# A change to a kernel

A Trainium2 kernel in raw Bass. Each change is traced through the code before it is run; then its result is given, and at the end why.

## The inputs

From the reference program:

~~~python
D_MODEL = 1024
BATCH = 1
SEQ = 256
DEPTH = 1
HEAD_DIM = 128
DSA_HEADS = 4
MOBA_HEADS = 4
IDX_HEADS = 8
IDX_DIM = 64
DSA_TOPK_MAX = 256
MOBA_BLOCK = 256
MOBA_TOPK = 3
D_FF = -(-8 * D_MODEL // 768) * 256
ROPE_THETA = 10000.0
EPS = 1e-6
NEG = -1e30
DSA_Q_BLOCK = 128
MOBA_Q_BLOCK = 32
DSA_W = DSA_HEADS * HEAD_DIM
MOBA_W = MOBA_HEADS * HEAD_DIM
IN_SIZES = (DSA_W, DSA_W, DSA_W, IDX_HEADS * IDX_DIM, IDX_DIM, IDX_HEADS,
            MOBA_W, MOBA_W, MOBA_W, D_MODEL, D_MODEL)
IN_W = sum(IN_SIZES)
N_MOD = 6
DEPTH_2 = 2
N_A_LAYERS = DEPTH_2 // 2
N_B_LAYERS = DEPTH_2 - N_A_LAYERS
D_FF_2 = 2816
CONV_WIDTH = 3
N_HEADS = 16
HEAD_DIM_2 = D_MODEL // N_HEADS
N_KV_GROUPS = 4
HEADS_PER_GROUP = N_HEADS // N_KV_GROUPS
CMP_BLOCK = 32
CMP_STRIDE = 16
CMP_HIDDEN = 4 * HEAD_DIM_2
SEL_BLOCK = 64
N_SELECT = 16
WINDOW = 512
N_BRANCH = 3
N_KV_SLOTS = 6
QUERY_CHUNK = 32
FORCE_SCORE = 1e9
MASK_SCORE = -1e30
_drawn_inputs = setup_inputs
def setup_inputs(seed=0):
    out = dict(first_inputs(seed))
    for name, value in second_inputs(seed + 1).items():
        if name != "x":
            out[name + "_2"] = value
    return out
def setup_inputs(seed=0):
    import zlib
    import numpy as np
    out = dict(_drawn_inputs(seed))
    spreads = {}
    factors = {'g_mix_norm': 3.996,
     'g_ffn_norm': 2.802,
     'g_q_dsa': 8.0,
     'g_k_dsa': 8.0,
     'g_q_moba': 8.0,
     'g_k_moba': 8.0,
     'ffn_norm_2': 4.331,
     'kv_norm_2': 8.0,
     'cmp_pos_2': 3.219,
     'cmp_b1_2': 61.434,
     'k_norm_2': 8.0,
     'q_norm_2': 8.0}
    for name, (base, spread) in spreads.items():
        noise = np.random.default_rng([zlib.crc32(name.encode()), seed]).standard_normal(out[name].shape)
        drawn = base * np.exp(spread * noise) if base else spread * noise
        out[name] = __import__('jax').numpy.asarray(drawn.astype(out[name].dtype))
    for name, factor in factors.items():
        out[name] = (out[name] * factor).astype(out[name].dtype)
    return out
~~~

## The kernel

This version passes the check below. Parts that the changes do not touch are left out, as marked.

~~~python
from contextlib import ExitStack
import numpy as np
import concourse.bass as bass
from concourse import mybir
ALU = mybir.AluOpType
ACT = mybir.ActivationFunctionType
F32 = mybir.dt.float32
F32R = mybir.dt.float32r
BF16 = mybir.dt.bfloat16
AX = mybir.AxisListType
P = 128
T = 256
TT = T // P
D = 1024
KT = D // P
FF = 2816
GC = 256
NJ = FF // GC
UNIT = 2048
RING = 3
EARLY = 6
HD = 128
# ... lines 23 to 25 left out
NQ, DH, NG = 16, 64, 4
CB, CS = 32, 16
NC = (T - CB) // CS + 1
# ... lines 29 to 33 left out
C_COSI, C_SINI, C_MASK, C_CM, C_CV, C_END = 768, 896, 1024, 1280, 1312, 1344
# ... lines 35 to 42 left out
        for tt in range(TT):
# ... lines 44 to 49 left out
    for tt in range(TT):
# ... lines 51 to 57 left out
def make_plan():
    plan, units = [], []
    def add(kind, **a):
        item = dict(a, kind=kind)
        plan.append(item)
        return item
    def lin(stage, chunk, parts, before_evac=()):
        for part in range(parts):
            add("lin", stage=stage, chunk=chunk, part=part, parts=parts, unit=len(units))
            units.append((stage, chunk, part))
        plan.extend(before_evac)
# ... lines 69 to 81 stand in the diff
        add("nq", pair=0)
        add("nmax", pair=0)
        for i in range(pairs + 4):
            if i < pairs:
# ... lines 86 to 105 left out
    def norm(n, plain):
        if plain:
            plan.extend(tgroup("norm", 4, norm=n))
            add("square")
        else:
            add("square")
            add("scale_x", norm=n)
            plan.extend(tgroup("normf", 4, norm=n))
# ... lines 114 to 125 left out
    def part(stage, chunk, number, parts, after=(), inside=()):
        subs = len(inside) if inside else 1
        for q in range(subs):
            add("lin", stage=stage, chunk=chunk, part=number, parts=parts, unit=len(units), sub=q, subs=subs)
            if inside:
                plan.extend(inside[q])
        units.append((stage, chunk, number))
        for a in after:
            plan.extend(a)
        add("then split", unit=len(units) - 1)
    def evac(stage, chunk=0):
        return [dict(kind="evac", stage=stage, chunk=chunk)]
# ... lines 138 to 173 left out
    inside = spread(steps, 4)
# ... lines 175 to 185 left out
    inside = spread(steps, 4)
# ... lines 187 to 196 left out
    part("bb", 1, 0, 1, [evac("bb", 0), mod_sum(11)])
    plan.extend(evac("bb", 1))
    add("mod_a", norm=1)
    plan.extend(tgroup("merged", 4))
# ... lines 201 to 213 stand in the diff
    part("cb", 1, 0, 2, [evac("cb", 0), conv[2]])
# ... lines 215 to 226 stand in the diff
    ffn(3, "f3", 6)
    add("xp", s=0)
    part("cm", 0, 0, 2)
# ... lines 230 to 235 left out
    plan.append(dict(kind="tp", stage="hc", g=0, c=1))
    add("cmp", s=1)
    plan.append(dict(kind="tp", stage="kc", g=0))
    norm(7, True)
    lin("qg", 0, 2)
    lin("gn", 0, 1)
# ... lines 242 to 251 stand in the diff
        while s <= upto and s < len(units):
            full.append(dict(kind="split", unit=s))
            s += 1
    for item in plan:
# ... lines 256 to 269 left out
    count = {}
    def number(key, n=1):
        count[key] = count.get(key, 0) + n
        return count[key] - n
    raw = []
    unit_raw, pair_after, pi_of = {}, {}, {}
    last_p = None
    for item in full:
# ... lines 278 to 282 left out
        if k == "mod":
            item["raw"] = len(raw)
            raw.append(("mod", item["m"], item["half"]))
        if k == "lin" and item["part"] == 0 and item.get("sub", 0) == 0:
            pi_of[item["stage"], item["chunk"]] = item["pi"] = number("pi")
# ... lines 288 to 295 stand in the diff
                item["rope"] = number("rope")
            if st in ("qb", "kb", "qa", "ka", "qg") or (st == "kv" and item["chunk"]):
                item["nq"] = number("nq")
# ... lines 299 to 310 left out
        if k == "ffn":
            item["tg"], item["hl"], item["gi"] = number("tg", NJ), number("hl", NJ), number("gi", NJ)
            for u in range(item["have"], min(item["unit"] + 3 * NJ + RING, len(units))):
                unit_raw[u] = len(raw)
# ... lines 315 to 321 stand in the diff
    find, made = {}, {}
    for item in full:
        k, st = item["kind"], item.get("stage")
# ... lines 325 to 335 left out
        if k == "lin":
            find["pi", st, item["chunk"]] = item["pi"]
            find["unit", st, item["chunk"]] = item["unit"]
        if k == "glu":
# ... lines 340 to 346 stand in the diff
    return full, units, raw, unit_raw, find, pair_after, freed
def turn(r):
    return (r - EARLY) // RING + 1
PAIRED = ("norm", "normf", "o", "merged")
def two_block_program(nc, A, out):
    plan, units, raws, unit_raw, find, pair_after, freed = make_plan()
# ... lines 353 to 358 left out
    plain = dict(ba=A["w_br_dsa"][0], bb=A["w_br_moba"][0], out1=A["w_out"][0], co=A["conv_w_out_2"][0],
                 kv=A["kv_w_2"], wo=A["nsa_w_o_2"][0])
    def unit_source(u):
        stage, c, part = units[u]
        ks = slice(4 * part, 4 * part + 4)
        if stage in in_at:
            if stage == "ki":
                return w_in[:, :, in_at["ki"]:in_at["ki"] + ID + IH], KT * (ID + IH)
            at = in_at[stage] + 512 * c
            return w_in[:, ks, at:at + 512], UNIT
        if stage in plain:
# ... lines 370 to 385 left out
    with ExitStack() as ctx:
# ... lines 387 to 389 left out
        def sem(name):
            if name not in sems:
                sems[name] = ctx.enter_context(nc.semaphore(name))
            return sems[name]
        raw = sb("raw_ring", [RING, UNIT])
        w_hi = sb("w_hi_ring", [RING, UNIT], F32R)
        w_lo = sb("w_lo_ring", [RING, UNIT], F32R)
        h_hi = sb("h_hi", [KT, T], F32R)
        h_lo = sb("h_lo", [KT, T], F32R)
        f_hi = sb("f_hi", [2, 2, T], F32R)
        f_lo = sb("f_lo", [2, 2, T], F32R)
# ... lines 401 to 404 left out
        glu_s = sb("glu_s", [TT, GC])
        glu_a = sb("glu_a", [TT, GC])
# ... lines 407 to 413 left out
        rstd = sb("rstd", [TT])
        qss = sb("qss", [TT, 8])
        qr = sb("qr", [TT, 8])
        half = sb("half", [16])
# ... lines 418 to 426 left out
        arena = sb("arena", [arena_size])
# ... lines 428 to 510 left out
        bank = [ctx.enter_context(nc.psum_tensor(f"bank{b}", [P, 512], F32)) for b in range(8)]
# ... lines 512 to 515 left out
        def wait_group(eng, tg):
            eng.wait_ge(sem(f"t_free{tg % 2}"), tg // 2 + 1)
# ... lines 518 to 522 left out
        def wait_product(eng, stage, chunk):
            eng.wait_ge(sem("unit_used"), find["unit", stage, chunk] + 1)
# ... lines 525 to 550 left out
        def _(sp):
# ... lines 552 to 569 left out
            while r < len(raws):
# ... lines 571 to 578 left out
                                sp.wait_ge(sem("raw_done"), raws[rr - RING][1] + 1 + i * 6)
# ... lines 580 to 588 left out
                if r < EARLY:
# ... lines 590 to 592 left out
                    if r == 2:
                        r1 = [A["g_mix_norm"], A["g_ffn_norm"], A["ffn_norm_2"], A["mix_norm_2"], A["kv_norm_2"], A["conv_w_2"], A["cmp_pos_2"]]
                        at = 0
# ... lines 596 to 613 left out
                sp.wait_ge(sem("x_ready"), 4 * 8)
# ... lines 615 to 617 left out
        def _(pool):
# ... lines 619 to 631 left out
            for item in plan:
# ... lines 633 to 646 left out
                if k == "evac" and item["stage"] == "qg":
                    pool.wait_ge(sem("qss_ready"), item["nq"] + 1)
                    c = item["chunk"]
                    inverse_root(rqn[:, :, 8 * c:8 * c + 8], qss[:, :, :], DH, -DH ** -0.5, "qr_ready")
# ... lines 651 to 657 stand in the diff
                    pool.dma_start(w2, A["cmp_w2_2"].rearrange("s (k p) d -> p s k d", p=P)).then_inc(sem("small_full"), 16)
                    pool.dma_start(b1r[0:1], A["cmp_b1_2"].rearrange("(o s) n -> o s n", o=1)).then_inc(sem("small_full"), 16)
                    pool.memset(v_bd, 0.0)
                    pool.memset(pc, 0.0)
                    pool.memset(hc_p, 0.0).then_inc(sem("zeros_ready"), 1)
# ... lines 663 to 668 stand in the diff
                if gate is not None:
                    act.wait_ge(sem("unit_used"), gate)
                words = unit_size(u)
                act.activation(w_hi[:, u % RING, 0:words], raw[:, r % RING, 0:words], ACT.Copy)\
                   .then_inc(sem("hi_ready"), 1)
            for item in plan:
                k = item["kind"]
                if k == "init":
# ... lines 677 to 681 left out
                    act.dma_start(b_row[0:1, :], A["b_mod"][0:1, 2 * D:3 * D]).then_inc(sem("b_row_full"), 16)
# ... lines 683 to 686 left out
                if k == "square":
# ... lines 688 to 691 left out
                        act.wait_ge(sem("x_ready"), 4 * xu[n])
                        act.wait_ge(sem("rstd_ready"), n)
# ... lines 694 to 699 stand in the diff
                    if st in PAIRED or st in ("qi", "qb", "kb", "qa", "ka", "ki", "kvt", "qn", "hc", "kc", "pc", "mrow") or \
                            (st == "p" and item["it"] % 2 == 0) or (st == "pn" and item["c"] % 2 == 0):
                        act.wait_ge(sem("t_done"), tg + 1)
                    free = sem(f"t_free{tg % 2}")
                    if st == "norm":
                        col = {2: 16, 3: 48, 4: 24, 5: 64, 6: 32, 7: 56, 8: 40}[item["norm"]]
                        for kk in range(2):
                            ins = act.activation(h_hi[:, 2 * g + kk, :], b[:, kk * T:(kk + 1) * T], ACT.Copy,
                                                 scale=cols1[:, col + 2 * g + kk:col + 2 * g + kk + 1])
                        ins.then_inc(sem("hi_t"), 1)
                    elif st == "normf":
# ... lines 711 to 713 left out
                        for kk in range(2):
                            c = 2 * g + kk
                            ins = act.activation(hf[:, kk, T * (g % 2):T * (g % 2) + T], b[:, kk * T:(kk + 1) * T], ACT.Identity,
                                                 scale=mod_s[:, n, c:c + 1], bias=modc[:, n, c:c + 1])
                        ins.then_inc(sem("hi_t"), 1)
                    elif st in ("o", "merged"):
                        kt = 2 * g
                        act.activation(h_hi[:, kt:kt + 2, :].rearrange("p a b -> p (a b)"), b[:, :], ACT.Copy)\
                           .then_inc(sem("hi_t"), 1)
                    elif st in ("qb", "kb", "qa", "ka"):
                        dst = (q_t if st[0] == "q" else k_t)[:, 2 * g:2 * g + 2, :].rearrange("p a b -> p (a b)")
                        act.activation(dst, b[:, :], ACT.Copy).then_inc(free, 1)
                    elif st == "mrow":
                        if item["of"] >= 2:
                            act.wait_ge(sem("t_done"), find["sum of", item["of"] - 2] + 1)
                        act.activation(acc[:, item["of"] % 2, :], b[:, :], ACT.Copy).then_inc(free, 1)
# ... lines 730 to 830 left out
                            act.wait_ge(sem("t_done"), find["tg", "qn", (0, 1)] + 1)
# ... lines 832 to 847 left out
                        act.wait_ge(sem("t_done"), find["tg", "p", it - 2] + 1)
# ... lines 849 to 862 left out
                if k == "nexp":
                    step, half_ = divmod(item["pair"], 2)
# ... lines 865 to 868 left out
                        act.wait_ge(sem("t_done"), find["tg", "step", step - 2] + 1)
                    for j in (2 * half_, 2 * half_ + 1):
                        for br in range(2):
                            h, c = 4 * g + j, 16 + 8 * step + 2 * j + br
                            ins = act.activation(p_n[:, step % 2, 2 * j + br, 0:n], bank[j][:, br * n:br * n + n], ACT.Exp,
                                                 scale=rqp[:, qt, h:h + 1], bias=mn[:, c:c + 1], accum_out=sm[:, c:c + 1])
# ... lines 875 to 881 left out
                if k == "xp":
                    act.wait_ge(sem("xp_full"), item["s"] + 1)
                    act.activation(xp_hi[:, :, :].rearrange("p a b -> p (a b)"), xpf.rearrange("p a b -> p (a b)"),
                                   ACT.Copy).then_inc(sem("xp_hi_ready"), 1)
                if k == "glu":
                    if item["j"] == 0:
                        act.wait_ge(sem("rstd_ready"), 4)
                    act.wait_ge(sem("unit_used"), item["unit"] + 2)
                    for tt in range(TT):
                        act.activation(glu_s[:, tt, :], bank[tt][:, 0:GC], ACT.Copy, scale=rstd[:, tt:tt + 1])\
                           .then_inc(sem("sg_ready"), 1)
                    act.wait_ge(sem("t_done"), item["tg"] + 1)
                    act.activation(v_t[:, 2 * item["j"]:2 * item["j"] + 2, 2:2 + T],
                                   bank[6 + item["tg"] % 2][:, :].rearrange("p (a t) -> p a t", a=2), ACT.Copy)\
                       .then_inc(sem(f"t_free{item['tg'] % 2}"), 1)
                if k == "ffn":
                    f = item["f"]
                    if f:
                        act.wait_ge(sem("rstd_ready"), item["norm"] + 1)
                    def step(jb, i=None):
                        two = lambda a: 0 if i is None else a * 2 * i
                        def next_split(q):
                            u = item["unit"] + (2 + 3 * (jb - 1) if jb else 0) + q + RING
                            if u >= len(units) or u < item["have"]:
                                return
                            split_at(u)
                        def split_at(u):
                            act.wait_ge(sem(f"raw_full{unit_raw[u] % RING}"), 32 * turn(unit_raw[u]) + two(32))
                            act.wait_ge(sem("unit_used"), u - RING + 1 + two(3))
# ... lines 911 to 948 stand in the diff
                dve.tensor_tensor(w_lo[:, u % RING, 0:words], raw[:, r % RING, 0:words],
                                  w_hi[:, u % RING, 0:words].bitcast(F32), ALU.subtract).then_inc(sem("raw_done"), 1)
            def rope(dst, src, cos, sin, heads, w, done=None):
# ... lines 952 to 961 left out
                tick.step(ins) if done is None else ins.then_inc(sem(done), 1)
            def update(tt, nb, src, how):
                xv = x[:, tt, 512 * nb:512 * nb + 512]
                if how == "half":
                    ins = dve.scalar_tensor_tensor(xv, src, 0.5, xv, ALU.mult, ALU.add)
                elif how == "one":
                    ins = dve.tensor_tensor(xv, src, xv, ALU.add)
                else:
                    g = gt[:, how, 512 * nb:512 * nb + 512]
                    tmp = rope_a if updates[0] % 2 else rope_b
                    if updates[0] >= 2:
                        dve.wait_ge(sem("x_ready"), updates[0] - 1)
                    tick.step(dve.tensor_tensor(tmp, src, g, ALU.mult))
                    ins = dve.tensor_tensor(xv, tmp, xv, ALU.add)
                ins.then_inc(sem("x_ready"), 1)
                updates[0] += 1
            for item in plan:
# ... lines 979 to 1005 left out
                        dve.wait_ge(sem("t_done"), tg + 1)
# ... lines 1007 to 1015 left out
                        dve.wait_ge(sem("hi_t"), item["hl"] + 1)
# ... lines 1017 to 1034 left out
                        dve.wait_ge(sem("t_done"), tg + 1)
# ... lines 1036 to 1043 left out
                        dve.wait_ge(sem("t_done"), tg + 1)
                        dve.tensor_copy(pt_s[:, item["it"] % 2, 0:n], b[:, 0:n]).then_inc(free, 1)
                    if st == "pn" and item["c"] % 2:
                        dve.wait_ge(sem("t_done"), tg + 1)
# ... lines 1048 to 1050 left out
                if k == "conv":
                    wait_group(dve, find["glu tg"])
                    wait_group(dve, find["glu tg"] - 1)
                    dve.wait_ge(sem("v_t_ready"), 1)
                    for kt in (2 * item["g"], 2 * item["g"] + 1):
                        cw = [cols1[:, 72 + 8 * w + kt:73 + 8 * w + kt] for w in range(3)]
                        cv = cv_t[:, kt, :]
# ... lines 1058 to 1060 left out
                if k == "evac":
                    st, c, pi = item["stage"], item["chunk"], item["pi"]
                    b = [bank[2 * (pi % 2) + tt] for tt in range(TT)]
                    free = sem(f"pair_free{pi % 2}")
                    if st in ("ba", "bb"):
# ... lines 1066 to 1069 left out
                        for tt in range(TT):
# ... lines 1071 to 1075 left out
                            else:
                                tick.step(dve.tensor_tensor(v, b[tt][:, :], v, ALU.mult))
                                ins = dve.tensor_tensor(sig[:, tt, 0, 512 * c:512 * c + 512],
# ... lines 1079 to 1086 stand in the diff
                        if item["nq"] == 0:
                            dve.wait_ge(sem("gains_full"), 16 * 4)
                            dve.wait_ge(sem("tables_full"), 16)
# ... lines 1090 to 1103 left out
                        dve.wait_ge(sem("t_done"), find["tg", before, 1] + 1)
# ... lines 1105 to 1130 left out
                            dve.wait_ge(sem("small_full"), 16 * 4)
# ... lines 1132 to 1138 left out
                            dve.wait_ge(sem("t_done"), find["tg", "kvt", (1, 1)] + 1)
# ... lines 1140 to 1161 left out
                        dve.scalar_tensor_tensor(sc, rl[:, hh, 0:n], wi[:, item["tt"], h:h + 1], prev, ALU.mult, ALU.add)\
# ... lines 1163 to 1190 left out
                    dve.tensor_scalar(o1[:, tt, at:at + HD], bank[6 + find["tg", "p", it] % 2][:, T:T + HD], rc[:, it:it + 1], None, ALU.mult)\
# ... lines 1192 to 1251 left out
                        dve.wait_ge(sem("t_done"), find["tg", "pc", (0, 0)] + 1)
# ... lines 1253 to 1298 left out
                if k == "glu":
                    gi = item["gi"]
                    if item["j"] == 0:
                        dve.memset(v_t[:, :, 0:2], 0.0).then_inc(sem("v_t_ready"), 1)
                    for tt in range(TT):
                        dve.wait_ge(sem("sg_ready"), 2 * gi + tt + 1)
                        dve.scalar_tensor_tensor(glu_a[:, tt, :], bank[tt][:, GC:2 * GC], rstd[:, tt:tt + 1], glu_s[:, tt, :],
                                                 ALU.mult, ALU.mult).then_inc(sem("act_ready"), 1)
                if k == "ffn":
                    f = item["f"]
                    def step(jb, i=None):
                        two = lambda a: 0 if i is None else a * 2 * i
                        def next_lo(q):
                            u = item["unit"] + (2 + 3 * (jb - 1) if jb else 0) + q + RING
# ... lines 1313 to 1367 stand in the diff
                    wv = [r_[:, u % RING, 512 * kk:512 * kk + 512] for r_ in (w_hi, w_lo)]
                    for tt in range(TT):
# ... lines 1370 to 1375 stand in the diff
                for tt in range(TT):
                    pe.wait_ge(sem("act_ready"), 2 * gi + tt + 1 + two(2))
                    for kk in range(2):
                        ins = pe.transpose(bank[6 + tg % 2][:, kk * T + tt * P:kk * T + (tt + 1) * P],
                                           glu_a[:, tt, kk * P:(kk + 1) * P], ident)
                ins.then_inc(sem("t_done"), 1)
            for item in plan:
# ... lines 1383 to 1390 left out
                if k == "lin":
                    st, c, part, u, pi = item["stage"], item["chunk"], item["part"], item["unit"], item["pi"]
                    sub, subs = item.get("sub", 0), item.get("subs", 1)
                    pe.wait_ge(sem("raw_done"), u + 1)
                    b = [bank[2 * (pi % 2) + tt] for tt in range(TT)]
                    if part == 0 and sub == 0:
                        if item["pair_before"]:
                            pe.wait_ge(sem(f"pair_free{pi % 2}"), item["pair_before"])
                        if st == "wo":
                            pe.wait_ge(sem("nexp_done"), 2 * len(NSA_STEPS))
                    if st == "cm":
                        pe.wait_ge(sem("xp_ready"), c + 1)
                        if part == 0:
                            pe.wait_ge(sem("small_full"), 16 * 4)
# ... lines 1405 to 1409 left out
                        ins.then_inc(sem("unit_used"), 1)
                        continue
                    n = {"ki": 72, "gn": 48}.get(st, 512)
                    k0 = {"ba": 0, "bb": 4}.get(st, 4 * part)
# ... lines 1414 to 1433 stand in the diff
                    wait_bank(pe, tg)
                    if "outputs" in item:
                        pe.wait_ge(sem("o_ready"), item["outputs"])
# ... lines 1437 to 1461 left out
                    elif st in ("norm", "normf", "o", "merged"):
                        if st == "norm":
                            pe.wait_ge(sem("x_ready"), 4 * xu[item["norm"]] - (2 if g < 2 else 0))
# ... lines 1465 to 1475 left out
                        for kk in range(2):
                            for tt in range(TT):
                                at = (2 * g + kk) * P
                                ins = pe.transpose(b[:, kk * T + tt * P:kk * T + (tt + 1) * P], src[:, tt, at:at + P], ident)
                    elif st in ("qb", "kb", "qa", "ka", "qi"):
                        pe.wait_ge(sem("rope_done"), ("qi", "qb", "kb", "qa", "ka").index(st) + 1)
                        for kk in range(2):
                            for tt in range(TT):
                                at = (2 * g + kk) * P
# ... lines 1485 to 1489 left out
                    elif st == "cb":
                        wait_pair(pe, find["pi", "cb", g // 2])
                        for kk in range(2):
                            for tt in range(TT):
                                at = (2 * g + kk) * P
# ... lines 1495 to 1533 left out
                    ins.then_inc(sem("t_done"), 1)
# ... lines 1535 to 1597 left out
                if k == "nq":
                    step, half_ = divmod(item["pair"], 2)
# ... lines 1600 to 1612 left out
                if k == "nv":
# ... lines 1614 to 1624 left out
                    for n_, (br, kt) in enumerate(units_):
                        wait_group(pe, last - len(units_) + 1 + n_)
                        pt = pt_n[:, (unit0 + n_) % 8, :].rearrange("p (m e q) -> p m e q", m=2, e=2)
                        for e in range(2):
                            pe.matmul(b[64 * e:64 * e + 64, 0:T].rearrange("p (m q) -> p m q", m=2), vn_s[:, br, kt, DH * g:DH * g + DH],
                                      pt[:, :, e, :], start=n_ == 0, stop=False)
# ... lines 1631 to 1641 stand in the diff
                    f = item["f"]
# ... lines 1643 to 1676 stand in the diff
                        step(j)
# ... lines 1678 to 1685 stand in the diff
        "cmp_b1_2", "cmp_w2_2", "k_norm_2", "nsa_w_qg_2", "q_norm_2", "nsa_w_o_2"]
def kernel(**inputs):
# ... lines 1688 to 1698 left out
    args["const"] = nc.dram_tensor("const_dram", (P, C_END), F32, kind="ExternalInput").ap()
# ... lines 1700 to 1703 left out
~~~

## The check

Each version is built for the chip and then run in the instruction-level simulator with its race detector on. The run must end, and the outputs must be finite and agree with the reference within bounds. A version can fail by a data race, a semaphore race, a deadlock, NaN or inf, wrong values, a read of memory that it has not written, or a refusal by the build. The simulator fills memory that was never written with NaN and refuses most reads of bytes that still belong to an earlier tile.

## Change 1, to the kernel above

~~~diff
--- before.py
+++ after.py
@@ -69,13 +69,38 @@
         add("evac", stage=stage, chunk=chunk)
     def tgroup(stage, n, **a):
         return [dict(a, kind="tp", stage=stage, g=g) for g in range(n)]
-    def ffn(f, stage, norm):
-        add("ffn", f=f, stage=stage, norm=norm, unit=len(units))
+    def ffn(f, stage, norm, then=None, begun=False):
+        body = add("ffn", f=f, stage=stage, norm=norm, unit=len(units) - (2 if begun else 0), begun=begun)
         for j in range(NJ + 1):
-            if j < NJ:
+            if j < NJ and not (begun and j == 0):
                 units.extend([(stage, j, 0), (stage, j, 1)])
             if j > 0:
                 units.append((stage + "_d", j - 1, 0))
+        for q in range(4):
+            if q == 3 and then:
+                plan.extend(tgroup("norm", 2, norm=then))
+            add("dn", of=body, q=q)
+    def norm_rest(n):
+        plan.extend(tgroup("norm", 4, norm=n)[2:])
+        add("square")
+    def begin_glu(stage, norm):
+        u = len(units)
+        units.extend([(stage, 0, 0), (stage, 0, 1)])
+        add("gu", unit=u, sub=0)
+        norm_rest(norm)
+        add("gu", unit=u, sub=1)
+    def lin_out(stage, then):
+        lin(stage, 0, 2)
+        add("lin", stage=stage, chunk=1, part=0, parts=2, unit=len(units))
+        units.append((stage, 1, 0))
+        u = len(units)
+        units.append((stage, 1, 1))
+        add("lin", stage=stage, chunk=1, part=1, parts=2, unit=u, sub=0, subs=2, by_tt=True)
+        add("evac", stage=stage, chunk=1, tt=0)
+        plan.extend(tgroup("norm", 2, norm=then))
+        add("lin", stage=stage, chunk=1, part=1, parts=2, unit=u, sub=1, subs=2, by_tt=True)
+        add("evac", stage=stage, chunk=1, tt=1)
+        add("then split", unit=u)
     def nsa_attention():
         pairs, unit = 2 * len(NSA_STEPS), 0
         add("nsa")
@@ -201,13 +226,14 @@
     for c in range(2):
         lin("out1", c, 2)
     norm(1, False)
-    ffn(0, "f0", 1)
-    norm(2, True)
-    ffn(1, "f1", 2)
-    norm(3, True)
+    ffn(0, "f0", 1, then=2)
+    begin_glu("f1", 2)
+    ffn(1, "f1", 2, then=3, begun=True)
+    begin_glu("cv", 3)
     for j in range(4):
-        add("glu", j=j, unit=len(units))
-        units.extend([("cv", j, 0), ("cv", j, 1)])
+        add("glu", j=j, unit=len(units) - (0 if j else 2))
+        if j:
+            units.extend([("cv", j, 0), ("cv", j, 1)])
     conv = [[dict(kind="conv", g=g)] for g in range(4)]
     part("cb", 0, 0, 2, [conv[0]])
     part("cb", 0, 1, 2, [conv[1]])
@@ -215,12 +241,13 @@
     part("cb", 1, 1, 2, [conv[3]])
     plan.extend(evac("cb", 1))
     plan.extend(tgroup("cb", 4))
-    for c in range(2):
-        lin("co", c, 2)
-    norm(4, True)
-    ffn(2, "f2", 4)
-    norm(5, True)
-    for c in range(3):
+    lin_out("co", 4)
+    begin_glu("f2", 4)
+    ffn(2, "f2", 4, then=5, begun=True)
+    part("kv", 0, 0, 2, inside=[tgroup("norm", 4, norm=5)[2:] + [dict(kind="square")], []])
+    part("kv", 0, 1, 2)
+    plan.extend(evac("kv", 0))
+    for c in range(1, 3):
         lin("kv", c, 2, before_evac=[dict(kind="tp", stage="kvt", g=g, c=c - 1) for g in range([0, 4, 2][c])])
     norm(6, True)
     plan.extend([dict(kind="tp", stage="kvt", g=g, c=2) for g in range(2)])
@@ -242,10 +269,9 @@
     lin("qg", 1, 2, before_evac=tgroup("qn", 2, c=0))
     plan.extend(tgroup("qn", 2, c=1))
     nsa_attention()
-    for c in range(2):
-        lin("wo", c, 2)
-    norm(8, True)
-    ffn(4, "f4", 8)
+    lin_out("wo", 8)
+    begin_glu("f4", 8)
+    ffn(4, "f4", 8, begun=True)
     full, s = [], 0
     def split(upto):
         nonlocal s
@@ -288,8 +314,12 @@
             item["pair_before"] = count.get(f"pair{item['pi'] % 2}", 0)
         elif k in ("lin", "evac"):
             item["pi"] = pi_of[item["stage"], item["chunk"]]
+        if k == "lin" and item.get("by_tt") and item["sub"] == 0:
+            item["half"] = number("half")
         if k == "evac":
             st = item["stage"]
+            if item.get("tt") == 0:
+                item["half"] = count["half"] - 1
             if st not in ("out1", "co", "wo"):
                 pair_after[item["pi"]] = number(f"pair{item['pi'] % 2}") + 1
             if st in ("qi", "qb", "kb", "qa", "ka"):
@@ -315,7 +345,7 @@
                 raw.append(("unit", u))
         if k == "glu":
             item["tg"], item["gi"] = number("tg"), number("gi")
-        if k in ("ffn", "glu", "nsa"):
+        if k in ("gu", "ffn", "glu", "nsa"):
             item["pairs_before"] = [count.get(f"pair{q}", 0) for q in range(2)]
         if k in ("qk", "sm", "pv") or (k == "tp" and item["stage"] == "p"):
             item["it"] = number("it " + k)
@@ -340,7 +370,7 @@
             find["glu tg"] = item["tg"]
         if k == "mod":
             find["raw", item["m"], item["half"]] = item["raw"]
-        if k in ("lin", "ffn", "glu"):
+        if k in ("lin", "gu", "ffn", "glu"):
             item["need"] = made
     freed = [("raw_done", r[1] + 1) if r[0] == "unit" else
              ("mod_used", find["of", r[1]] + 1) if r[2] == 0 else ("t_done", find["tg", "mrow", r[1]] + 1) for r in raw]
@@ -651,7 +681,7 @@
                 if k == "cmp" and item["s"] == 0:
                     pool.wait_ge(sem("qss_ready"), item["nq"] + 1)
                     inverse_root(qr[0:60, 0, 0:1], qss[0:60, 0, 0:1], DH, 1.0, "qr_ready")
-                if k == "lin" and item["stage"] == "kv" and item["chunk"] == 0 and item["part"] == 0:
+                if k == "lin" and item["stage"] == "kv" and item["chunk"] == 0 and item["part"] == 0 and item["sub"] == 0:
                     pool.wait_ge(sem("x_ready"), 4 * xu[5])
                     pool.dma_start(kgb[:, 0:3, :], A["k_norm_2"].rearrange("(o a) b -> o a b", o=1).to_broadcast([P, 3, DH])).then_inc(sem("small_full"), 16)
                     pool.dma_start(kgb[:, 3, :], A["q_norm_2"].to_broadcast([P, DH])).then_inc(sem("small_full"), 16)
@@ -663,6 +693,7 @@
         @block.scalar
         def _(act):
             tick = Tick(act, "act_tick")
+            after_norm = []
             act.dma_start(x[:, :, :], A["x"][0].rearrange("(t p) d -> p t d", p=P)).then_inc(sem("x_full"), 16)
             def split(u, r, gate):
                 act.wait_ge(sem(f"raw_full{r % RING}"), 32 * turn(r))
@@ -694,6 +725,9 @@
                     for tt in range(TT):
                         ins = act.activation(junk[:, :], x[:, tt, :], ACT.Square, accum_out=ss[:, tt:tt + 1])
                         tick.step(ins) if tt < TT - 1 else ins.then_inc(sem("ss_ready"), 1)
+                if k in ("square", "xp") and after_norm:
+                    u = after_norm.pop()
+                    split(u, unit_raw[u], u - RING + 1)
                 if k == "tp":
                     st, tg, g = item["stage"], item["tg"], item["g"]
                     b = bank[6 + tg % 2]
@@ -911,38 +945,34 @@
                             act.activation(w_hi[:, u % RING, :], raw[:, unit_raw[u] % RING, :], ACT.Copy)\
                                .then_inc(sem("hi_ready"), 1)
                         qs = [0, 1, 2] if jb else [0, 1]
-                        if jb < NJ:
-                            next_split(0)
-                            act.wait_ge(sem("unit_used"), item["unit"] + 3 * jb + (1 if jb else 2) + two(3))
-                            for tt in range(TT):
-                                act.activation(glu_s[:, tt, :], bank[tt][:, 0:GC], ACT.Silu,
-                                               scale=rstd[:, tt:tt + 1] if f else 1.0).then_inc(sem("sg_ready"), 1)
-                            if jb < NJ - 1:
-                                for q in qs[1:]:
-                                    next_split(q)
-                            tg = item["tg"] + jb
-                            act.wait_ge(sem("t_done"), tg + 1 + two(1))
-                            act.activation(f_hi[:, jb % 2, :, :].rearrange("p a b -> p (a b)"), bank[6 + tg % 2][:, :],
-                                           ACT.Copy).then_inc(sem("hi_t"), 1)
-                            if jb == NJ - 1:
-                                for q in qs[1:]:
-                                    next_split(q)
-                        else:
-                            u = item["unit"] + 3 * NJ - 1 + RING
-                            if u < len(units):
-                                split_at(u)
+                        next_split(0)
+                        act.wait_ge(sem("unit_used"), item["unit"] + 3 * jb + (1 if jb else 2) + two(3))
+                        for tt in range(TT):
+                            act.activation(glu_s[:, tt, :], bank[tt][:, 0:GC], ACT.Silu,
+                                           scale=rstd[:, tt:tt + 1] if f else 1.0).then_inc(sem("sg_ready"), 1)
+                        for q in qs[1:] if jb < NJ - 1 else [1]:
+                            next_split(q)
+                        tg = item["tg"] + jb
+                        act.wait_ge(sem("t_done"), tg + 1 + two(1))
+                        act.activation(f_hi[:, jb % 2, :, :].rearrange("p a b -> p (a b)"), bank[6 + tg % 2][:, :],
+                                       ACT.Copy).then_inc(sem("hi_t"), 1)
+                        if jb == NJ - 1:
+                            next_split(2)
                     first, turns = ffn_loop()
                     for j in range(first):
                         step(j)
                     with act.Fori(0, turns) as i:
                         for h in range(2):
                             step(first + h, i)
-                    for j in range(first + 2 * turns, NJ + 1):
+                    for j in range(first + 2 * turns, NJ):
                         step(j)
+                    u = item["unit"] + 3 * NJ - 1 + RING
+                    if u < len(units):
+                        after_norm.append(u)
         @block.vector
         def _(dve):
             tick = Tick(dve, "dve_tick")
-            updates, after_norm = [0], []
+            updates, after_norm, after_update = [0], [], []
             def lo_split(u, r, two=lambda a: 0):
                 dve.wait_ge(sem("hi_ready"), u + 1 + two(3))
                 words = unit_size(u)
@@ -1079,8 +1109,11 @@
                                                         sig[:, tt, 0, 512 * c:512 * c + 512], v, ALU.add)
                                 ins.then_inc(free, 1) if tt else tick(ins)
                     elif st in ("out1", "co", "wo"):
-                        wait_product(dve, st, c)
-                        for tt in range(TT):
+                        for tt in range(TT) if "tt" not in item else [item["tt"]]:
+                            if item.get("tt") == 0:
+                                dve.wait_ge(sem("half_done"), item["half"] + 1)
+                            else:
+                                wait_product(dve, st, c)
                             update(tt, c, b[tt][:, :], 0 if st == "out1" else "one")
                     elif st in ("qb", "kb", "qa", "ka"):
                         gi = ("qa", "ka", "qb", "kb").index(st)
@@ -1313,55 +1346,54 @@
                             if u >= len(units) or u < item["have"]:
                                 return
                             lo_split(u, unit_raw[u], two)
-                        if jb < NJ:
-                            next_lo(0)
-                            for tt in range(TT):
-                                dve.wait_ge(sem("sg_ready"), 2 * (item["gi"] + jb) + tt + 1 + two(2))
-                                dve.scalar_tensor_tensor(glu_a[:, tt, :], bank[tt][:, GC:2 * GC], rstd[:, tt:tt + 1] if f else 1.0,
-                                                         glu_s[:, tt, :], ALU.mult, ALU.mult).then_inc(sem("act_ready"), 1)
-                            if jb < NJ - 1:
-                                for q in ([1, 2] if jb else [1]):
-                                    next_lo(q)
-                            tg = item["tg"] + jb
-                            dve.wait_ge(sem("hi_t"), item["hl"] + jb + 1 + two(1))
-                            dve.tensor_tensor(f_lo[:, jb % 2, :, :].rearrange("p a b -> p (a b)"), bank[6 + tg % 2][:, :],
-                                              f_hi[:, jb % 2, :, :].rearrange("p a b -> p (a b)").bitcast(F32), ALU.subtract)\
-                               .then_inc(sem(f"t_free{tg % 2}"), 1)
-                            if jb == NJ - 1:
-                                for q in (1, 2):
-                                    next_lo(q)
-                        else:
-                            for nb in range(2):
-                                for tt in range(TT):
-                                    if 2 * nb + tt < 3:
-                                        dve.wait_ge(sem("d_done"), 3 * f + 2 * nb + tt + 1)
-                                    else:
-                                        dve.wait_ge(sem("unit_used"), item["unit"] + 3 * NJ)
-                                    update(tt, nb, bank[2 + 2 * tt + nb][:, :], "half" if f else 1)
+                        next_lo(0)
+                        for tt in range(TT):
+                            dve.wait_ge(sem("sg_ready"), 2 * (item["gi"] + jb) + tt + 1 + two(2))
+                            dve.scalar_tensor_tensor(glu_a[:, tt, :], bank[tt][:, GC:2 * GC], rstd[:, tt:tt + 1] if f else 1.0,
+                                                     glu_s[:, tt, :], ALU.mult, ALU.mult).then_inc(sem("act_ready"), 1)
+                        for q in [1, 2] if 0 < jb < NJ - 1 else [1]:
+                            next_lo(q)
+                        tg = item["tg"] + jb
+                        dve.wait_ge(sem("hi_t"), item["hl"] + jb + 1 + two(1))
+                        dve.tensor_tensor(f_lo[:, jb % 2, :, :].rearrange("p a b -> p (a b)"), bank[6 + tg % 2][:, :],
+                                          f_hi[:, jb % 2, :, :].rearrange("p a b -> p (a b)").bitcast(F32), ALU.subtract)\
+                           .then_inc(sem(f"t_free{tg % 2}"), 1)
                     first, turns = ffn_loop()
                     for j in range(first):
                         step(j)
                     with dve.Fori(0, turns) as i:
                         for h in range(2):
                             step(first + h, i)
-                    for j in range(first + 2 * turns, NJ + 1):
+                    for j in range(first + 2 * turns, NJ):
                         step(j)
                     u = item["unit"] + 3 * NJ - 1 + RING
                     if u < len(units):
+                        after_update.append(u - 1)
                         after_norm.append(u)
+                if k == "dn":
+                    body, q = item["of"], item["q"]
+                    nb, tt = divmod(q, 2)
+                    if q < 3:
+                        dve.wait_ge(sem("d_done"), 3 * body["f"] + q + 1)
+                    else:
+                        dve.wait_ge(sem("unit_used"), body["unit"] + 3 * NJ)
+                    update(tt, nb, bank[2 + 2 * tt + nb][:, :], "half" if body["f"] else 1)
+                    if q == 3 and after_update:
+                        u = after_update.pop()
+                        lo_split(u, unit_raw[u])
         @block.tensor
         def _(pe):
-            def free_pairs(item):
-                for q, n in enumerate(item["pairs_before"]):
-                    if n:
-                        pe.wait_ge(sem(f"pair_free{q}"), n)
+            def free_pairs(item, pairs=(0, 1)):
+                for q in pairs:
+                    if item["pairs_before"][q]:
+                        pe.wait_ge(sem(f"pair_free{q}"), item["pairs_before"][q])
             def three(dst, hi, lo, whi, wlo, start, stop):
                 pe.matmul(dst, hi, whi, start=start, stop=False)
                 pe.matmul(dst, hi, wlo, start=False, stop=False)
                 return pe.matmul(dst, lo, whi, start=False, stop=stop)
-            def glu_unit(u, half_, need=None, two=lambda a: 0):
+            def glu_unit(u, half_, need=None, two=lambda a: 0, kks=range(4)):
                 pe.wait_ge(sem("raw_done"), u + 1 + two(3))
-                for kk in range(4):
+                for kk in kks:
                     kt = 4 * half_ + kk
                     if need is not None and kt % 2 == 0:
                         wait_group(pe, need[str(kt)])
@@ -1370,6 +1402,10 @@
                         ins = three(bank[tt][:, :], h_hi[:, kt, tt * P:(tt + 1) * P], h_lo[:, kt, tt * P:(tt + 1) * P],
                                     wv[0], wv[1], kt == 0, kt == KT - 1)
                 return ins
+            def down_product(u, fb, kk, nb, tt, start, stop):
+                at = D * kk + 512 * nb
+                return three(bank[2 + 2 * tt + nb][:, :], f_hi[:, fb, kk, tt * P:(tt + 1) * P], f_lo[:, fb, kk, tt * P:(tt + 1) * P],
+                             w_hi[:, u % RING, at:at + 512], w_lo[:, u % RING, at:at + 512], start, stop)
             def glu_transposes(tg, gi, two=lambda a: 0, one=0):
                 if tg >= 2:
                     pe.wait_ge(sem(f"t_free{tg % 2}"), tg // 2 + one)
@@ -1414,20 +1450,22 @@
                     kts = range(KT) if n < 512 else range(k0, k0 + 4)
                     single = st in ("ki", "gn", "ba", "bb")
                     for q, kt in enumerate(kts):
-                        if q * subs // len(kts) != sub:
+                        if "by_tt" not in item and q * subs // len(kts) != sub:
                             continue
                         if kt % 2 == 0 and st == "wo":
                             pe.wait_ge(sem("nout_done"), kt + 2)
                         elif kt % 2 == 0:
                             wait_group(pe, item["need"][str(kt)])
                         wv = [r_[:, u % RING, n * q:n * q + n] for r_ in (w_hi, w_lo)]
-                        for tt in range(TT):
+                        for tt in range(TT) if "by_tt" not in item else [sub]:
                             first_ = q == 0 and (single or part == 0)
                             last_ = q == len(kts) - 1 and (single or part == 1)
                             ins = three(b[tt][:, 0:n], h_hi[:, kt, tt * P:(tt + 1) * P], h_lo[:, kt, tt * P:(tt + 1) * P],
                                         wv[0], wv[1], first_, last_)
                     if sub == subs - 1:
                         ins.then_inc(sem("unit_used"), 1)
+                    elif "by_tt" in item:
+                        ins.then_inc(sem("half_done"), 1)
                 if k == "tp":
                     st, tg, g = item["stage"], item["tg"], item["g"]
                     b = bank[6 + tg % 2]
@@ -1631,11 +1669,17 @@
                     for m in range(2):
                         ins = pe.matmul(b[:, m * P:(m + 1) * P], v_bd[:, g, m * P:(m + 1) * P], pc_t[:, qt, g, :], start=False, stop=m == 1)
                     ins.then_inc(sem("nv_done"), 1)
+                if k == "gu":
+                    kks = range(2 * item["sub"], 2 * item["sub"] + 2)
+                    if item["sub"] == 0:
+                        free_pairs(item, (0,))
+                    ins = glu_unit(item["unit"], 0, item["need"], kks=kks)
+                    if item["sub"]:
+                        ins.then_inc(sem("unit_used"), 1)
                 if k == "glu":
                     u, gi = item["unit"], item["gi"]
-                    if item["j"] == 0:
-                        free_pairs(item)
-                    glu_unit(u, 0, item["need"] if item["j"] == 0 else None).then_inc(sem("unit_used"), 1)
+                    if item["j"]:
+                        glu_unit(u, 0).then_inc(sem("unit_used"), 1)
                     glu_unit(u + 1, 1, item["need"] if item["j"] == 0 else None).then_inc(sem("unit_used"), 1)
                     glu_transposes(item["tg"], gi)
                 if k == "ffn":
@@ -1643,34 +1687,22 @@
                     def step(jb, i=None):
                         two = lambda a: 0 if i is None else a * 2 * i
                         u = item["unit"] + (2 + 3 * (jb - 1) if jb else 0)
-                        if jb < NJ:
-                            need = item["need"] if jb == 0 else None
+                        need = item["need"] if jb == 0 else None
+                        if jb or not item["begun"]:
                             glu_unit(u, 0, need, two).then_inc(sem("unit_used"), 1)
-                            glu_unit(u + 1, 1, need, two).then_inc(sem("unit_used"), 1)
-                            u += 2
+                        glu_unit(u + 1, 1, need, two).then_inc(sem("unit_used"), 1)
+                        u += 2
                         if jb > 0:
                             tg = item["tg"] + jb - 1
                             pe.wait_ge(sem("raw_done"), u + 1 + two(3))
                             pe.wait_ge(sem(f"t_free{tg % 2}"), tg // 2 + 1 + (0 if i is None else i))
                             fb = (jb - 1) % 2
-                            order = [(nb, tt) for nb in range(2) for tt in range(TT)] if jb == NJ else \
-                                    [(nb, tt) for tt in range(TT) for nb in range(2)]
-                            if jb == NJ:
-                                for n_, (nb, tt) in enumerate(order):
-                                    for kk in range(2):
-                                        ins = three(bank[2 + 2 * tt + nb][:, :], f_hi[:, fb, kk, tt * P:(tt + 1) * P], f_lo[:, fb, kk, tt * P:(tt + 1) * P],
-                                                    w_hi[:, u % RING, D * kk + 512 * nb:D * kk + 512 * nb + 512],
-                                                    w_lo[:, u % RING, D * kk + 512 * nb:D * kk + 512 * nb + 512], False, kk == 1)
-                                    ins.then_inc(sem("d_done" if n_ < 3 else "unit_used"), 1)
-                            else:
-                                for kk in range(2):
-                                    for nb, tt in order:
-                                        ins = three(bank[2 + 2 * tt + nb][:, :], f_hi[:, fb, kk, tt * P:(tt + 1) * P], f_lo[:, fb, kk, tt * P:(tt + 1) * P],
-                                                    w_hi[:, u % RING, D * kk + 512 * nb:D * kk + 512 * nb + 512],
-                                                    w_lo[:, u % RING, D * kk + 512 * nb:D * kk + 512 * nb + 512], jb == 1 and kk == 0, False)
-                                ins.then_inc(sem("unit_used"), 1)
-                        if jb < NJ:
-                            glu_transposes(item["tg"] + jb, item["gi"] + jb, two, 0 if i is None else i)
+                            for kk in range(2):
+                                for tt in range(TT):
+                                    for nb in range(2):
+                                        ins = down_product(u, fb, kk, nb, tt, jb == 1 and kk == 0, False)
+                            ins.then_inc(sem("unit_used"), 1)
+                        glu_transposes(item["tg"] + jb, item["gi"] + jb, two, 0 if i is None else i)
                     free_pairs(item)
                     first, turns = ffn_loop()
                     for j in range(first):
@@ -1678,8 +1710,18 @@
                     with pe.Fori(0, turns) as i:
                         for h in range(2):
                             step(first + h, i)
-                    for j in range(first + 2 * turns, NJ + 1):
+                    for j in range(first + 2 * turns, NJ):
                         step(j)
+                if k == "dn":
+                    body, q = item["of"], item["q"]
+                    u, tg = body["unit"] + 3 * NJ - 1, body["tg"] + NJ - 1
+                    nb, tt = divmod(q, 2)
+                    if q == 0:
+                        pe.wait_ge(sem("raw_done"), u + 1)
+                        wait_group(pe, tg)
+                    for kk in range(2):
+                        ins = down_product(u, (NJ - 1) % 2, kk, nb, tt, False, kk == 1)
+                    ins.then_inc(sem("d_done" if q < 3 else "unit_used"), 1)
 _INS = ["x", "c", "w_mod", "b_mod", "g_mix_norm", "g_ffn_norm", "w_in", "g_q_dsa", "g_k_dsa", "g_q_moba", "g_k_moba",
         "w_br_dsa", "w_br_moba", "w_out", "w_gate_up", "w_down", "ffn_norm_2", "ffn_w_gate_up_2", "ffn_w_down_2",
         "mix_norm_2", "conv_w_in_2", "conv_w_2", "conv_w_out_2", "kv_norm_2", "kv_w_2", "cmp_pos_2", "cmp_w1_2",
~~~

### Trace

1. The hunks in order.
- Plan helpers: `ffn` gains `then`/`begun` and four `dn` items. New are `norm_rest`, `begin_glu` (two `gu` items round the rest of a norm) and `lin_out` (last part split by `tt`).
- Plan calls: f0, f1, cv, co, f2, kv, wo and f4 are re-sequenced.
- Numbering: `half` is new, and `gu` gets `pairs_before` and `need`.
- Pool: the kv loads run only at `sub` 0.
- ACT: the split of unit U+35 moves to the next `square`/`xp`. The jb == NJ branch goes, and q=1 moves before `f_hi`.
- DVE: out1/co/wo evac works per `tt` with `half_done`. The updates move to `dn`, and the lo split of U+34 follows `dn` 3.
- PE: `free_pairs` takes pairs, `glu_unit` takes `kks`, `down_product` is new, `by_tt` lin, `gu`, `dn`.

2. Unit arithmetic. NJ = 11, so an ffn at U owns U..U+32. `gu` takes U and U+1 out of the list early; `len(units) - 2` gives back U, and the loop skips only j = 0's append. For cv, j = 0 also takes `len(units) - 2`. The order stays glu, glu, then down per later step, and the last down unit is U+32 = `body["unit"] + 3 * NJ - 1`.

3. Are ring splits still in order on both engines? On ACT, jb=0 gives U+3 and U+4, jb=5 gives U+17..U+19, and jb=10 gives U+32, U+33 (before `f_hi`) and U+34 (after). U+35 comes at the next `square` or `xp`. The next ffn's step 0 asks for U+36, after that square; for kv, the square is inside part 0, before its "then split". On DVE, jb=10 does U+32 and U+33, `dn` 3 does U+34, and `after_norm` does U+35; the line that pops the last is left out, and its list is unchanged.

4. Do the moved splits wait in a circle? U+33 before `f_hi` needs `unit_used` U+31, meaning unit U+30, which PE issues before that step's transposes. Its raw slot needs lo U+30, done in step 9. U+35's raw slot needs lo U+32, the first split of step 10. At `xp` the ACT split stands ahead of `act.wait_ge(sem("xp_full"), ...)`, so DVE may take either order. No cycle appears.

5. The `dn` sequence for f0. PE issues q=0,1,2, transposes g0 and g1, then q=3. Transposes g<2 wait for `4 * xu - 2`, the two nb=0 updates from q=0 and q=1; they read columns 0..511, while q=2,3 update 512..1023. DVE runs q0,q1,q2, lo g0, lo g1, q3, with its hi_t coming from ACT, which needs only `t_done`. Removed with jb == NJ were the waits on `raw_done` u+1 and `t_free`; both return at `q == 0`. `f_hi` slot (NJ-1)%2 = 0 matches jb=10. `d_done` reaches 3f+q+1, as before.

6. PSUM at the begun glu. `gu` writes banks 0 and 1 while `dn` results sit in 2..5. The old readers of 0 and 1 (`glu_s`, `glu_a`) finished before the f0 transposes, which waited on `act_ready`. The next down product into 2..5 starts at jb=1. Step 0's second unit waits for need["4"], and that transpose waits for full `x_ready`, so update q=3 is over. The start flag is kt == 0 in sub 0 only; sub 1 has kt 2,3 and accumulates.

7. co then f2: could `gu` sub 0 overwrite a bank that evac tt=1 is still reading? Its waits reach only lo g0, which DVE does before evac tt=1, so bank parity decides. Counting `pi` from the input widths: qa, ka, va, qi, ki, qb, kb, vb give 8, the two gates 4, ba, bb, out1 6; total 18. So cb is 18, 19 and co is 20, 21. Chunk 1 is odd, in banks 2 and 3. Chunk 0 used 0 and 1, and its updates are what transposes g0, g1 wait for. For wo: kv 22..24, cm 25, 26 (two chunks, judging by `xp_ready` c+1; part of that plan is left out), qg/gn 27..29, wo 30, 31. Chunk 1 is odd again.

8. co sub 1 runs after norm groups g0, g1. Data: part 1 reads kt 4..7, while the groups write `h_hi` 0..3, whose part-0 reads precede those transposes on PE; the Trainium skill states that MATMULs start and complete in program order. So the bytes are disjoint.

9. co sub 1 also reads `item["need"]["4"]` after the norm's g=0 was recorded. Would it wait for norm g2, issued later, and hang? That depends on whether `made` is replaced or mutated, in left-out lines. A single dict mutated throughout would already give every item the kernel's last groups. The string keys fit a copy per group, which leaves "4" and "6" at cb's groups. Printed lines show no fault, though certainty is missing here. wo avoids it by `nout_done`.

10. `by_tt`. Sub 0 covers q=0..3 for tt=0 and increments `half_done`; sub 1 covers tt=1 and `unit_used`. Evac tt=0 waits for half+1 (1 for co, 2 for wo), tt=1 for the product. `item["half"]` of the evac is count-1, the same number. The four `x_ready` increments keep their order.

11. kv. Inside has two entries, so sub 0 takes kt 0,1 (need "0") and sub 1 kt 2,3 (need "2"), both made before. `sub` exists on the only kv item with chunk 0 part 0. Pool keeps `4 * xu[5]`, which `dn` 3 supplies without Pool, so its loads still follow all of f2.

12. `rstd` and cv. f1 uses end before `dn` 3; the next square needs full `x_ready`, so a new `rstd` cannot land early. ACT's j=0 wait for `rstd_ready` 4 stands. PE's j=0 skips unit U, already counted by `gu` sub 1, so `unit_used` keeps its total. The new operands are old tiles in old roles, and no buffer is added.

13. Weighing. The riskiest new access is `gu` sub 0 into banks 0 and 1 beside the evac of co/wo tt=1; the odd `pi` puts that evac in bank 3. Next is the `need` dict of co sub 1, resting on unseen lines that the string keys make likely benign; if it failed, PE would hang. Nothing printed produces a failure, so the forecast is a pass.

Verdict before the run: it passes the check (chance of passing: 82 in 100).

### Result

The version passed the check. It also gave the right result on a Trainium2 chip.

## Why change 1 passed

A near version failed with a data race:

~~~text
RaceCondition: Single-core race (core 0)
WRITE(arena) without proper synchronization with prior op WRITE(arena) that updates small_full to 16, but this WRITE only waited on small_full >= 0. Both are SDMA packets (numbered per (queue, engine) ring, over the whole run, in the order their producers registered them): prior is packets on SWDGE queue 0 (qPoolDynamic) engines 0,1,2,3,4,5,6,7,8,9,10,11,12,13,14,15 (#0 on engine 0); current is packets on SWDGE queue 0 (qPoolDynamic) engines 0,1,2,3,4,5,6,7,8,9,10,11,12,13,14,15 (#4 on engine 0): same ring (engine 0), but no packet from #0 up to (not including) #4 carries DMB or WB, and a bit  [cut]
[cut]
~~~

From that version to this one:

~~~diff
--- before.py
+++ after.py
@@ -682,5 +682,5 @@
                     pool.wait_ge(sem("qss_ready"), item["nq"] + 1)
                     inverse_root(qr[0:60, 0, 0:1], qss[0:60, 0, 0:1], DH, 1.0, "qr_ready")
-                if k == "lin" and item["stage"] == "kv" and item["chunk"] == 0 and item["part"] == 0:
+                if k == "lin" and item["stage"] == "kv" and item["chunk"] == 0 and item["part"] == 0 and item["sub"] == 0:
                     pool.wait_ge(sem("x_ready"), 4 * xu[5])
                     pool.dma_start(kgb[:, 0:3, :], A["k_norm_2"].rearrange("(o a) b -> o a b", o=1).to_broadcast([P, 3, DH])).then_inc(sem("small_full"), 16)
~~~

The place most likely to break among those a run has tested is the new `part("kv", 0, 0, 2, inside=[..., []])`. `part` adds one `lin` item per entry of `inside`, so there are now two items with stage "kv", chunk 0, part 0, with `sub` 0 and 1. The Pool block that issues four `small_full` loads and three memsets is guarded by those fields. The added `and item["sub"] == 0` keeps it to one run. The other `lin` items without a `sub` key fail an earlier test, so the lookup is safe.

The near version lacks that term, and nothing else differs. Its Pool block runs twice, eight loads in all. The message reports two arena writes on `qPoolDynamic`, packets #0 and #4 on engine 0, the later one having "only waited on small_full >= 0". With four loads per run, #4 is likely the first load of the second run, rewriting `kgb`; the message names no tile, and the arena's map is left out.

The deciding rule is in the message and in the Trainium skill's DMA page: one queue and engine alone do not order the writes of two DMAs, and here, as the message puts it, the later write had "only waited on small_full >= 0".

The trace in hindsight. The forecast was right. Step 11 met the deciding lines but misread them: "the only kv item with chunk 0 part 0" is false, since `inside` has two entries and `part` makes two such items, as the step's own sub 0 and sub 1 show; the added term picks one, and the repeated loads were never considered.

Step 7's "Its waits reach only lo g0" omits `raw_done` at u+1 and `pair_free0`; its bank conclusion does not depend on them.

Step 9 rested on left-out lines and a guess about the `need` dict; the pass settles that co's sub 1 does not hang there. Step 3's DVE pop and step 7's `pi` count (input chunks, `cm`) also rested on left-out lines.

To carry over. When a plan item is split into several with the same stage, chunk and part, check every engine's one-time block keyed on those fields, since a repeated DMA load rewrites its tile with no wait between the writes.
